# A change to a kernel

A Trainium2 kernel in Tile. Each change is traced through the code before it is run; then its result is given, and at the end why.

## The reference

~~~python
import math
import jax, jax.numpy as jnp
from jax import lax
import numpy as np
D_MODEL = 1024
BATCH = 1
SEQ = 512
DEPTH = 1
POOL_GROUPS = 4
POOL_WINDOWS = (2, 4, 8, 16)
POOL_WIDTH = D_MODEL // 2
POOL_GROUP_DIM = POOL_WIDTH // POOL_GROUPS
N_HEADS = 8
QK_NOPE_DIM = 128
QK_ROPE_DIM = 64
V_DIM = 128
Q_LORA = D_MODEL // 4
KV_LORA = D_MODEL // 8
QK_DIM = QK_NOPE_DIM + QK_ROPE_DIM
ROPE_THETA = 10000.0
Q_BLOCK = 128
D_FF = 4 * D_MODEL
EPS = 1e-6
IN_COLS = POOL_WIDTH + Q_LORA + KV_LORA + QK_ROPE_DIM + 2 * D_MODEL
SPLITS = tuple(np.cumsum([POOL_WIDTH, Q_LORA, KV_LORA, QK_ROPE_DIM, D_MODEL]).tolist())
kernel_name = "hybrid_pool_mla_gated_block"
def rmsnorm(x, g):
    xf = x.astype(jnp.float32)
    xf = xf * lax.rsqrt(jnp.mean(xf * xf, axis=-1, keepdims=True) + EPS)
    return (xf * g.astype(jnp.float32)).astype(x.dtype)
def rope(x, cos, sin):
    x1, x2 = jnp.split(x, 2, axis=-1)
    return jnp.concatenate([x1 * cos - x2 * sin, x2 * cos + x1 * sin], axis=-1)
def causal_window_mean(u, w):
    s = u.shape[1]
    cs = jnp.cumsum(u, axis=1)
    lag = jnp.pad(cs[:, : s - w], ((0, 0), (w, 0), (0, 0)))
    count = jnp.minimum(jnp.arange(1, s + 1), w).astype(jnp.float32)
    return (cs - lag) / count[None, :, None]
def pool_mixer(u, pool_w, pool_scale, w_proj):
    b, s, _ = u.shape
    ug = u.reshape(b, s, POOL_GROUPS, POOL_GROUP_DIM)
    pooled = []
    for g, w in enumerate(POOL_WINDOWS):
        ui = ug[:, :, g].astype(jnp.float32)
        pooled.append(causal_window_mean(ui, w) - ui)
    pooled = jnp.stack(pooled, axis=2).astype(u.dtype)
    mixed = jnp.einsum('bsgc,gcd->bsgd', pooled, pool_w).reshape(b, s, POOL_WIDTH)
    return (mixed * pool_scale) @ w_proj
def mla_mixer(c_q, c_kv, k_rope_in, cos, sin, g_q, w_uq, g_kv, w_ukv, w_proj):
    b, s, _ = c_q.shape
    q = (rmsnorm(c_q, g_q) @ w_uq).reshape(b, s, N_HEADS, QK_DIM)
    q_nope, q_rope = q[..., :QK_NOPE_DIM], q[..., QK_NOPE_DIM:]
    q_rope = rope(q_rope, cos[:, :, None, :], sin[:, :, None, :])
    kv = (rmsnorm(c_kv, g_kv) @ w_ukv).reshape(b, s, N_HEADS, QK_NOPE_DIM + V_DIM)
    k_nope, v = kv[..., :QK_NOPE_DIM], kv[..., QK_NOPE_DIM:]
    k_rope = rope(k_rope_in, cos, sin)
    scale = 1.0 / math.sqrt(QK_DIM)
    k_idx = jnp.arange(s)
    def block(i):
        start = i * Q_BLOCK
        qn = lax.dynamic_slice_in_dim(q_nope, start, Q_BLOCK, axis=1)
        qr = lax.dynamic_slice_in_dim(q_rope, start, Q_BLOCK, axis=1)
        sc = (jnp.einsum('bqhd,bkhd->bhqk', qn, k_nope)
              + jnp.einsum('bqhd,bkd->bhqk', qr, k_rope)).astype(jnp.float32) * scale
        q_idx = start + jnp.arange(Q_BLOCK)
        mask = k_idx[None, :] <= q_idx[:, None]
        p = jax.nn.softmax(jnp.where(mask, sc, -jnp.inf), axis=-1).astype(v.dtype)
        return jnp.einsum('bhqk,bkhd->bqhd', p, v)
    o = lax.map(block, jnp.arange(s // Q_BLOCK))
    o = jnp.transpose(o, (1, 0, 2, 3, 4)).reshape(b, s, N_HEADS * V_DIM)
    return o @ w_proj
def setup_inputs(seed: int = 0) -> dict:
    key = jax.random.key(seed)
    ks = jax.random.split(key, 24)
    L, D = DEPTH, D_MODEL
    def w(k, shape, fan_in):
        return jax.random.normal(k, shape, jnp.float32) * fan_in ** -0.5
    def gain(k, shape):
        return 1.0 + 0.01 * jax.random.normal(k, shape, jnp.float32)
    x = jax.random.normal(ks[0], (BATCH, SEQ, D), jnp.float32)
    offsets = jax.random.randint(ks[1], (BATCH, 1), 0, 1024, jnp.int32)
    positions = (jnp.arange(SEQ, dtype=jnp.int32)[None, :] + offsets).astype(jnp.int32)
    return {
        "x": x,
        "positions": positions,
        "g_mix": gain(ks[2], (L, D)),
        "w_in": w(ks[3], (L, D, IN_COLS), D),
        "b_gate": 0.01 * jax.random.normal(ks[4], (L, 2 * D), jnp.float32),
        "pool_w": w(ks[5], (L, POOL_GROUPS, POOL_GROUP_DIM, POOL_GROUP_DIM), POOL_GROUP_DIM),
        "pool_scale": gain(ks[6], (L, POOL_WIDTH)),
        "w_pool_proj": w(ks[7], (L, POOL_WIDTH, D), POOL_WIDTH),
        "g_q": gain(ks[8], (L, Q_LORA)),
        "w_uq": w(ks[9], (L, Q_LORA, N_HEADS * QK_DIM), Q_LORA),
        "g_kv": gain(ks[10], (L, KV_LORA)),
        "w_ukv": w(ks[11], (L, KV_LORA, N_HEADS * (QK_NOPE_DIM + V_DIM)), KV_LORA),
        "w_attn_proj": w(ks[12], (L, N_HEADS * V_DIM, D), N_HEADS * V_DIM),
        "w_out": w(ks[13], (L, D, D), D),
        "g_mlp": gain(ks[14], (L, D)),
        "w_mlp_in": w(ks[15], (L, D, D_FF), D),
        "w_mlp_out": w(ks[16], (L, D_FF, D), D_FF),
        "g_final": gain(ks[17], (D,)),
    }
def reference(x, positions, g_mix, w_in, b_gate, pool_w, pool_scale, w_pool_proj,
              g_q, w_uq, g_kv, w_ukv, w_attn_proj, w_out, g_mlp, w_mlp_in,
              w_mlp_out, g_final):
    half = QK_ROPE_DIM // 2
    inv_freq = ROPE_THETA ** (-jnp.arange(half, dtype=jnp.float32) / half)
    ang = positions.astype(jnp.float32)[..., None] * inv_freq
    cos = jnp.cos(ang).astype(x.dtype)
    sin = jnp.sin(ang).astype(x.dtype)
    for l in range(DEPTH):
        h = rmsnorm(x, g_mix[l])
        z = h @ w_in[l]
        u_pool, c_q, c_kv, k_rope_in, gate_a, gate_b = jnp.split(z, SPLITS, axis=-1)
        gate_a = jax.nn.sigmoid(gate_a + b_gate[l, :D_MODEL])
        gate_b = jax.nn.sigmoid(gate_b + b_gate[l, D_MODEL:])
        a = pool_mixer(u_pool, pool_w[l], pool_scale[l], w_pool_proj[l])
        bm = mla_mixer(c_q, c_kv, k_rope_in, cos, sin, g_q[l], w_uq[l], g_kv[l],
                       w_ukv[l], w_attn_proj[l])
        x = x + (gate_a * a + gate_b * bm) @ w_out[l]
        hm = rmsnorm(x, g_mlp[l])
        x = x + jnp.square(jax.nn.relu(hm @ w_mlp_in[l])) @ w_mlp_out[l]
    return rmsnorm(x, g_final)
_drawn_inputs = setup_inputs
def setup_inputs(seed=0):
    import zlib
    import numpy as np
    out = dict(_drawn_inputs(seed))
    spreads = {}
    factors = {'g_mix': 8.0,
     'b_gate': 37.645,
     'pool_scale': 39.856,
     'g_q': 41.95,
     'g_kv': 44.45,
     'g_mlp': 40.453,
     'g_final': 32.812}
    for name, (base, spread) in spreads.items():
        noise = np.random.default_rng([zlib.crc32(name.encode()), seed]).standard_normal(out[name].shape)
        drawn = base * np.exp(spread * noise) if base else spread * noise
        out[name] = __import__('jax').numpy.asarray(drawn.astype(out[name].dtype))
    for name, factor in factors.items():
        out[name] = (out[name] * factor).astype(out[name].dtype)
    return out
~~~

## The kernel

This version passes the check below. Parts that the changes do not touch are left out, as marked.

~~~python
import math
from contextlib import ExitStack
import numpy as np
import concourse.bass as bass
import concourse.tile as tile
from concourse import mybir
from concourse._compat import with_exitstack
from concourse.masks import make_identity, make_causal_mask
F32 = mybir.dt.float32
F32R = mybir.dt.float32r
I32 = mybir.dt.int32
AF = mybir.ActivationFunctionType
# ... lines 13 to 15 left out
P = 128
S = 512
D = 1024
NT = S // P
KD = D // P
NH = 8
DN = 128
DR = 64
DV = 128
QL = 256
KVL = 128
PW = 512
WINDOWS = (2, 4, 8, 16)
FF = 4096
EPS = 1e-6
SCALE = 1.0 / math.sqrt(DN + DR)
C_Q = PW
C_GA = PW + QL + KVL + DR
C_GB = C_GA + D
# ... lines 35 to 41 stand in the diff
                 w_out, g_mlp, w_mlp_in, w_mlp_out, g_final, inv_freq, inv_count, out):
    nc = tc.nc
    def pool(stack, name, bufs=1, space=None, side=None):
        kw = {} if space is None else {"space": space}
        if side is not None:
            kw["side"] = side
        return stack.enter_context(tc.tile_pool(name=name, bufs=bufs, reuse_waits="tile", **kw))
    def f32(ap):
        return ap.bitcast(F32)
    def split(src, hi, lo, lo_eng=None):
        nc.scalar.copy(hi, src)
        (lo_eng or nc.vector).tensor_tensor(out=lo, in0=src, in1=f32(hi), op=ALU.subtract)
    def mm3(acc, whi, wlo, ahi, alo, first, last):
        nc.tensor.matmul(acc, whi, ahi, start=first, stop=False)
        nc.tensor.matmul(acc, whi, alo, start=False, stop=False)
        nc.tensor.matmul(acc, wlo, ahi, start=False, stop=last)
    const = pool(ctx, "const")
    wp = pool(ctx, "wp")
    small = pool(ctx, "small", bufs=4)
    spill = ctx.enter_context(tc.tile_pool(name="spill", bufs=1, space=bass.MemoryType.DRAM))
    ident = const.tile([P, P], F32, name="ident")
# ... lines 63 to 65 left out
    bg, psc = vec[:, :2 * KD], vec[:, 2 * KD:]
    def rstd_of(ms, n, tag):
        v = small.tile([P, n], F32, name=tag + "v", tag=tag + "v")
        nc.vector.tensor_scalar_add(v, ms, EPS)
        r = small.tile([P, n], F32, name=tag + "r", tag=tag + "r")
        nc.gpsimd.tensor_tensor(out=r, in0=v, in1=neghalf[:, :n], op=ALU.pow)
        return r
    nchunk = [0]
# ... lines 74 to 82 stand in the diff
            return raw, hi, lo
        split(raw[:, :cols], hi[:, :cols], lo[:, :cols])
        return hi, lo
    def chunk(src, a, b, own=None):
        v = lambda t: t[:, :a * b].rearrange("p (a b) -> p a b", a=a)
        hi, lo = load_chunk([(v, src)], a * b, own=own)
        return v(hi), v(lo)
    w_in_v = w_in.rearrange("(k p) c -> p k c", p=P)
    x_v = x.rearrange("(t p) d -> t p d", p=P)
    def proj_t(acc, w, a_hi, a_lo, k0, k1, kn):
        whi, wlo = w
        for k in range(k0, k1):
            mm3(acc, whi[:, k, :], wlo[:, k, :], a_hi[:, k, :], a_lo[:, k, :], k == 0, k == kn - 1)
    def norm_rows(xt, t, g_bc, tmp, tag):
        junk = tmp.tile([P, D], F32, name=f"{tag}junk{t}", tag="junk", bufs=1)
        ms = small.tile([P, 1], F32, name=f"{tag}ms{t}", tag=tag + "ms")
        nc.scalar.activation(junk, xt, AF.Square, scale=1.0 / math.sqrt(D), accum_out=ms)
        r = rstd_of(ms, 1, tag)
        h = tmp.tile([P, D], F32, name=f"{tag}h{t}", tag="hrow")
        for c in range(2):
            cs = slice(c * 512, (c + 1) * 512)
            nc.vector.scalar_tensor_tensor(out=h[:, cs], in0=xt[:, cs], scalar=r, in1=g_bc[:, cs],
                                           op0=ALU.mult, op1=ALU.mult)
        return h
    def transpose_rows(h, t, hi, lo, psT, tag):
        for half in range(2):
            pt = psT.tile([P, 4, P], F32, name=f"{tag}pt{t}_{half}", tag="T")
            for j in range(4):
                k = half * 4 + j
                nc.tensor.transpose(pt[:, j, :], h[:, k * P:(k + 1) * P], ident)
            dst = (slice(None), slice(half * 4, half * 4 + 4), slice(t * P, (t + 1) * P))
            split(pt, hi[dst], lo[dst])
# ... lines 115 to 117 left out
    hp = pool(early, "hp", side="right")
    h_hi = hp.tile([P, KD, S], F32R, name="h_hi")
    h_lo = hp.tile([P, KD, S], F32R, name="h_lo")
    lat = pool(early, "lat", side="right")
    cq_hi = lat.tile([P, 2, S], F32R, name="cq_hi")
    cq_lo = lat.tile([P, 2, S], F32R, name="cq_lo")
    ckv_hi = lat.tile([P, S], F32R, name="ckv_hi")
    ckv_lo = lat.tile([P, S], F32R, name="ckv_lo")
    kr_hi = lat.tile([P, S], F32R, name="kr_hi")
    kr_lo = lat.tile([P, S], F32R, name="kr_lo")
# ... lines 128 to 133 stand in the diff
    vs, qs, hs, vw, ww = {}, {}, {}, {}, {}
    def project_w(h):
        if h % 2 == 0:
            vr = pj.tile([P, 3, DV], F32, name=f"vr{h}", tag="wr", bufs=1)[:, :2, :]
            vwh = pj.tile([P, 2 * DV], F32R, name=f"vwh{h}", tag="vwh", bufs=1)
            vwl = pj.tile([P, 2 * DV], F32R, name=f"vwl{h}", tag="vwl", bufs=1)
            nc.sync.dma_start(vr, ukv_v[:, h:h + 2, DN:])
            split(vr.rearrange("p a b -> p (a b)"), vwh, vwl)
# ... lines 142 to 147 left out
        split(wr, wh, wl)
        ww[h] = wh, wl
    def project(h):
        if h % 2 == 0:
            vwh, vwl = vw.pop(h)
            v_hi = pj.tile([P, NT, 2 * DV], F32R, name=f"vhi{h}", tag="vhi")
            v_lo = pj.tile([P, NT, 2 * DV], F32R, name=f"vlo{h}", tag="vlo")
            for t2 in range(2):
                ps = psM.tile([P, 2, 2 * DV], F32, name=f"vps{h}_{t2}", tag="mm")
                for j in range(2):
                    tok = slice((2 * t2 + j) * P, (2 * t2 + j + 1) * P)
                    a = ps[:, j, :]
                    nc.tensor.matmul(a, ckv_hi[:, tok], vwh, start=True, stop=False)
                    nc.tensor.matmul(a, ckv_hi[:, tok], vwl, start=False, stop=False)
                    nc.tensor.matmul(a, ckv_lo[:, tok], vwh, start=False, stop=True)
                ts2 = slice(2 * t2, 2 * t2 + 2)
                split(ps, v_hi[:, ts2, :], v_lo[:, ts2, :])
            pt = psT.tile([P, S], F32, name=f"qrt{h}", tag="T")
            for t in range(NT):
                nc.tensor.transpose(pt[:, t * P:(t + 1) * P], qr[:, t, h * DR:(h + 2) * DR], ident)
            for j in range(2):
                q2 = pj.tile([P, S], F32R, name=f"qst{h + j}", tag=f"qst{j}")
                mine, other = slice(j * DR, (j + 1) * DR), slice((1 - j) * DR, (2 - j) * DR)
                nc.scalar.copy(q2[mine], pt[mine])
                nc.vector.tensor_tensor(out=q2[other], in0=pt[mine], in1=f32(q2[mine]), op=ALU.subtract)
                qs[h + j] = q2
                vs[h + j] = v_hi, v_lo
        wh, wl = ww.pop(h)
# ... lines 176 to 179 left out
        ps = psM.tile([P, S], F32, name=f"qps{h}", tag="mm")
        proj_t(ps, (wh, wl), cq_hi, cq_lo, 0, 2, 2)
        nc.scalar.mul(q_hi, ps, SCALE)
        nc.vector.scalar_tensor_tensor(out=q_lo, in0=ps, scalar=SCALE, in1=f32(q_hi),
                                       op0=ALU.mult, op1=ALU.subtract)
        ps = psM.tile([P, S], F32, name=f"kps{h}", tag="mm")
        mm3(ps, wh[:, 2, :], wl[:, 2, :], ckv_hi, ckv_lo, True, True)
        split(ps, k_hi, k_lo)
        hs[h] = q_hi, q_lo, k_hi, k_lo
    with ExitStack() as pre:
# ... lines 190 to 195 left out
        tmp = pool(nrm, "tmp", bufs=2)
        pre.enter_context(tc.manual_schedule(engines=ENGINES))
        pos_i = tb.tile([P, NT], I32, name="pos_i")
        frq = tb.tile([P, 32], F32, name="frq")
        xs = [tmp.tile([P, D], F32, name=f"x{t}", tag="xt", bufs=4) for t in range(NT)]
        g_bc = tmp.tile([P, D], F32, name="g_bc", tag="g_bc", bufs=1)
# ... lines 202 to 206 left out
        nc.sync.dma_start(frq, inv_freq.partition_broadcast(P))
        nc.sync.dma_start(g_bc, g_mix.partition_broadcast(P))
# ... lines 209 to 211 left out
        lw = [(lv(hi), lv(lo)) for _, hi, lo in lraw]
        for t in (2, 3):
            nc.sync.dma_start(xs[t], x_v[t])
        nc.sync.dma_start(gl_bc[:, :QL], g_q.partition_broadcast(P))
        nc.sync.dma_start(gl_bc[:, QL:], g_kv.partition_broadcast(P))
        nc.sync.dma_start(vrow[:2 * KD, :], b_gate.rearrange("(k p) -> k p", p=P))
        nc.sync.dma_start(vrow[2 * KD:, :], pool_scale.rearrange("(k p) -> k p", p=P))
        nc.sync.dma_start(icnt, inv_count.partition_broadcast(P))
        wz = tmp.tile([P, 512], F32, name="wz", tag="wz", bufs=1)
# ... lines 221 to 224 left out
        make_identity(nc, ident)
        make_causal_mask(nc, mask, mask_val=-3.0e38)
        ck, sk, cq, sq = (tb.tile([P, NT, 2, 32], F32, name=n) for n in ("ck", "sk", "cq", "sq"))
        def rotary_tables():
            pos_f = tb.tile([P, NT], F32, name="pos_f")
            nc.vector.tensor_copy(pos_f, pos_i)
            ang = tb.tile([P, NT, 32], F32, name="ang")
            for t in range(NT):
# ... lines 233 to 271 left out
        def latents_mm(t, ks, passes):
            if t not in lat_ps:
                lat_ps[t] = psM.tile([P, 512], F32, name=f"lat{t}", tag="mm"), []
            ps, done = lat_ps[t]
            tok = slice(t * P, (t + 1) * P)
            for k in ks:
                whi, wlo = lw[k // 2]
# ... lines 279 to 283 left out
        def latents_end(t):
            ps = lat_ps.pop(t)[0]
            junk = tmp1.tile([P, QL], F32, name=f"ljunk{t}", tag="ljunk", bufs=1)
            ms = small.tile([P, 2], F32, name=f"lms{t}", tag="lms")
            nc.scalar.activation(junk, ps[:, :QL], AF.Square, scale=1.0 / math.sqrt(QL), accum_out=ms[:, 0:1])
            nc.scalar.activation(junk[:, :KVL], ps[:, QL:QL + KVL], AF.Square,
                                 scale=1.0 / math.sqrt(KVL), accum_out=ms[:, 1:2])
# ... lines 291 to 306 left out
        def latents_t(t):
            tok = slice(t * P, (t + 1) * P)
            pt = psS.tile([P, 4, P], F32, name=f"lpt{t}", tag="S")
# ... lines 310 to 314 left out
        def square(t):
            junk = tmp.tile([P, D], F32, name=f"n1junk{t}", tag="junk", bufs=1)
# ... lines 317 to 319 left out
        def scale_rows(t, r):
            h = tmp.tile([P, D], F32, name=f"n1h{t}", tag="hrow")
            for c in range(2):
                cs = slice(c * 512, (c + 1) * 512)
# ... lines 324 to 326 left out
        def lat_hi(c):
            raw, hi, _ = lraw[c]
            nc.scalar.copy(hi[:, :2 * LAT], raw[:, :2 * LAT])
        def lat_lo(c, eng):
            raw, hi, lo = (t[:, :2 * LAT] for t in lraw[c])
# ... lines 332 to 334 left out
        def pool_in(g):
            ps = psM.tile([P, S], F32, name=f"u{g}", tag="mm")
            whi, wlo = W.pop(("u", g))
# ... lines 338 to 371 left out
        def q_rotary(t):
            whi, wlo = qw[0]
            tok = slice(t * P, (t + 1) * P)
            ps = psS.tile([P, 512], F32, name=f"qrps{t}", tag="S")
            for k in range(2):
# ... lines 377 to 379 left out
                nc.tensor.matmul(ps, cq_lo[:, k, tok], whi[:, c], start=False, stop=k == 1)
# ... lines 381 to 383 left out
            cb = cq[:, t].rearrange("p a b -> p (a b)").unsqueeze(1).to_broadcast([P, NH, DR])
            nc.vector.tensor_mul(t1.rearrange("p h a b -> p h (a b)"), ps.rearrange("p (h c) -> p h c", h=NH), cb)
            for a in range(2):
                sb = sq[:, t, a, :].unsqueeze(1).to_broadcast([P, NH, 32])
                nc.vector.tensor_mul(t2[:, :, a, :], psv[:, :, 1 - a, :], sb)
            nc.gpsimd.tensor_tensor(out=qr[:, t, :], in0=t1.rearrange("p h a b -> p (h a b)"),
                                    in1=t2.rearrange("p h a b -> p (h a b)"), op=ALU.add)
        pp_v = w_pool_proj.rearrange("(k p) c -> p k c", p=P)
        sgs = {}
        def load_a(d):
            W["a", d] = chunk(w_in_v[:, :, C_GA + d * P:C_GA + (d + 1) * P], KD, P)
        def load_p(d):
            W["p", d] = chunk(pp_v[:, :, 2 * d * P:2 * (d + 1) * P], 4, 2 * P)
        def gate_a(d):
            wc = W.pop(("a", d))
            ps = psM.tile([P, S], F32, name=f"ga{d}", tag="mm")
            proj_t(ps, wc, h_hi, h_lo, 0, KD, KD)
# ... lines 401 to 403 left out
        def pool_proj(d):
            c = slice(d % 2 * P, (d % 2 + 1) * P)
            pa = psM.tile([P, S], F32, name=f"pa{d}", tag="mm")
            proj_t(pa, [w[:, :, c] for w in W["p", d // 2]], mx_hi, mx_lo, 0, 4, 4)
# ... lines 408 to 417 left out
        for _ in range(NWARM):
            nc.tensor.matmul(warm, wz[:, :P], wz, start=True, stop=True)
        rot = rotary_tables()
        C = [(2 * c, 2 * c + 1) for c in range(4)]
        HH, LH, HL = (0,), (1,), (2,)
        next(rot)
        r0 = square(0)
        next(rot)
        h0 = scale_rows(0, r0)
        r1 = square(1)
        next(rot)
        transpose_rows(h0, 0, h_hi, h_lo, psT, "n1")
        next(rot)
        lat_hi(0)
        latents_mm(0, C[0], HH)
# ... lines 433 to 436 left out
        latents_mm(0, C[0], LH)
        latents_mm(0, C[1], HH)
        lat_hi(2)
        transpose_rows(h1, 1, h_hi, h_lo, psT, "n1")
        latents_mm(0, C[1], LH)
        latents_mm(0, C[0], HL)
# ... lines 443 to 445 left out
        latents_mm(0, C[2], HH + LH)
        latents_mm(1, C[0] + C[1], HH)
        latents_mm(0, C[1], HL)
        r2 = square(2)
        latents_mm(1, C[0], LH + HL)
        latents_mm(0, C[3], HH + LH)
        latents_mm(0, C[2], HL)
        next(rot)
        r3 = square(3)
        h2 = scale_rows(2, r2)
        latents_mm(0, C[3], HL)
        latents_mm(1, C[1], LH + HL)
        next(rot)
        transpose_rows(h2, 2, h_hi, h_lo, psT, "n1")
        h3 = scale_rows(3, r3)
        for _ in rot:
            pass
        latents_mm(1, C[2] + C[3], HH + LH + HL)
        latents_end(0)
        transpose_rows(h3, 3, h_hi, h_lo, psT, "n1")
        latents_mm(2, C[0] + C[1], HH + LH + HL)
        latents_end(1)
        latents_mm(2, C[2] + C[3], HH + LH + HL)
        latents_t(0)
        latents_mm(3, C[0] + C[1], HH + LH + HL)
# ... lines 471 to 473 left out
        latents_mm(3, C[2] + C[3], HH + LH + HL)
        load_u(1)
        latents_end(3)
        pv = psT.tile([P, 20], F32, name="pv", tag="T")
        nc.tensor.transpose(pv, vrow, ident[:20, :20])
        nc.vector.tensor_copy(vec, pv)
# ... lines 480 to 510 stand in the diff
        mixer.close()
# ... lines 512 to 533 stand in the diff
        pool_proj(7)
    mid, heads = ExitStack(), ExitStack()
    oh = pool(heads, "oh")
    o_hi = oh.tile([P, NH, S], F32R, name="o_hi")
    o_lo = oh.tile([P, NH, S], F32R, name="o_lo")
    with ExitStack() as att:
        at = pool(att, "at", bufs=2)
# ... lines 541 to 547 left out
        def scores(h, i):
            q_hi, q_lo, k_hi, k_lo = hs[h]
            q2 = qs[h]
            tok = slice(i * P, (i + 1) * P)
            n = (i + 1) * P
            nn = max(n, 2 * P)
            ps = psS.tile([P, S], F32, name=f"s{h}_{i}", tag="S")
            a = ps[:, :nn]
            nc.tensor.matmul(a, q_hi[:, tok], k_hi[:, :nn], start=True, stop=False)
            nc.tensor.matmul(a, q_hi[:, tok], k_lo[:, :nn], start=False, stop=False)
            nc.tensor.matmul(a, q_lo[:, tok], k_hi[:, :nn], start=False, stop=False)
            nc.tensor.matmul(a, q2[:, tok], kr_hi[:, :nn], start=False, stop=False)
            nc.tensor.matmul(a, q2[:, tok], kr_lo[:, :nn], start=False, stop=True)
            nc.vector.tensor_add(ps[:, tok], ps[:, tok], mask)
            nm = small.tile([P, 1], F32, name=f"nm{h}_{i}", tag="nm")
            nc.vector.tensor_reduce(out=nm, in_=ps[:, :n], axis=AX.X, op=ALU.max, negate=True)
            pr = at.tile([P, n], F32, name=f"p{h}_{i}", tag=f"pr{i}", bufs=1)
            sm = small.tile([P, 1], F32, name=f"sm{h}_{i}", tag="sm")
            nc.scalar.activation(pr, ps[:, :n], AF.Exp, bias=nm, accum_out=sm)
            rs = small.tile([P, 1], F32, name=f"rs{h}_{i}", tag="rs")
# ... lines 568 to 570 left out
        def weights_t(h, i):
            p_hi, p_lo = ps_of[h]
            pr = pr_of.pop((h, i))
            tok = slice(i * P, (i + 1) * P)
            pt = psT.tile([P, NT, P], F32, name=f"ptr{h}_{i}", tag="T")
            for j in range(i + 1):
                nc.tensor.transpose(pt[:, j, :], pr[:, j * P:(j + 1) * P], ident)
            m = min(i + 1, 3)
            split(pt[:, :m, :], p_hi[:, :m, tok], p_lo[:, :m, tok])
            if i == 3:
                split(pt[:, 3, :], p_hi[:, 2, P:2 * P], p_lo[:, 2, P:2 * P])
        def values(h):
            p_hi, p_lo = ps_of.pop(h)
            hs.pop(h)
            v_hi, v_lo = vs[h]
            hv = slice((h % 2) * DV, (h % 2 + 1) * DV)
            po = psM.tile([P, S], F32, name=f"po{h}", tag="mm")
            for j in range(NT):
                q0 = min(j, 2) * P
                a, b = (p[:, j, q0:] if j < 3 else p[:, 2, :2 * P] for p in (p_hi, p_lo))
                mm3(po[:, q0:], v_hi[:, j, hv], v_lo[:, j, hv], a, b, j == 0, j == NT - 1)
            split(po, o_hi[:, h, :], o_lo[:, h, :])
        def gate_b():
            load = lambda d: chunk(w_in_v[:, :, C_GB + d * P:C_GB + (d + 1) * P], KD, P)
            nxt = load(0)
            for d in range(KD):
                wc = nxt
                ps = psM.tile([P, S], F32, name=f"gb{d}", tag="mm")
                for k in range(KD):
                    proj_t(ps, wc, h_hi, h_lo, k, k + 1, KD)
                    if k == 3 and d + 1 < KD:
                        nxt = load(d + 1)
                    if k == KD - 1:
                        gb = at.tile([P, S], F32, name=f"gbs{d}", tag="gbs", bufs=1)
                        nc.scalar.copy(gb, ps)
                        nc.sync.dma_start(gB[:, d, :], gb)
                    yield
        steps = gate_b()
        def fill(n):
            for _ in range(n):
                next(steps)
        for h in range(NH):
# ... lines 613 to 618 stand in the diff
            if h:
                values(h - 1)
            weights_tiles(h)
            weights_t(h, 0)
            scores(h, 3)
# ... lines 624 to 627 left out
            fill(2 if h + 1 < NH else 5)
            weights_t(h, 3)
            fill(2)
        values(NH - 1)
        fill(5)
# ... lines 633 to 641 stand in the diff
    yp = pool(mid, "yp", side="right")
    y_hi = yp.tile([P, KD, S], F32R, name="y_hi")
    y_lo = yp.tile([P, KD, S], F32R, name="y_lo")
    with ExitStack() as post:
        tmp = pool(post, "tmp3", bufs=2)
        ap_v = w_attn_proj.rearrange("(k p) c -> p k c", p=P)
        for d in range(KD):
            wc = chunk(ap_v[:, :, d * P:(d + 1) * P], KD, P)
            gb = tmp.tile([P, S], F32, name=f"gbl{d}", tag="gbl")
            nc.sync.dma_start(gb, gB[:, d, :])
            ya = tmp.tile([P, S], F32, name=f"yal{d}", tag="yal")
            nc.sync.dma_start(ya, yA[:, d, :])
            sg = tmp.tile([P, S], F32, name=f"sgb{d}", tag="sgb")
            nc.scalar.activation(sg, gb, AF.Sigmoid, bias=bg[:, KD + d:KD + d + 1])
            ps = psM.tile([P, S], F32, name=f"bm{d}", tag="mm")
            proj_t(ps, wc, o_hi, o_lo, 0, KD, KD)
            y = tmp.tile([P, S], F32, name=f"y{d}", tag="y")
# ... lines 659 to 664 stand in the diff
    def rows_mm(acc, a_hi, a_lo, w_hi, w_lo, first, last, again=False):
        nc.tensor.matmul(acc, a_hi, w_hi, start=first, stop=False, skip_group_check=again)
# ... lines 667 to 688 stand in the diff
            tok = slice(t * P, (t + 1) * P)
            xr = tmp.tile([P, 512], F32, name=f"xr{c}_{t}", tag="xr")
            nc.sync.dma_start(xr, x_v[t][:, cs])
            acc = psM.tile([P, 512], F32, name=f"wo{c}_{t}", tag="mm")
            for k in range(KD):
                whi, wlo = wo[c, k // 2]
                rows_mm(acc, y_hi[:, k, tok], y_lo[:, k, tok], whi[:, k % 2, :], wlo[:, k % 2, :], k == 0, k == KD - 1)
                if c == 0 and t == NT - 1 and k % 2:
                    load_out(1, k // 2)
# ... lines 698 to 723 stand in the diff
    def pair_of(raw):
        npair[0] += 1
        hi = wp.tile([P, 1024], F32R, name=f"xhi{npair[0]}", tag="whi", bufs=4)
# ... lines 727 to 760 stand in the diff
            row = xa[:, t, cs]
# ... lines 762 to 768 stand in the diff
        def end():
            r = small.tile([P, 1], F32, name=f"fr{t}", tag="fr")
            nc.gpsimd.tensor_tensor(out=r, in0=v, in1=neghalf[:, 0:1], op=ALU.pow)
            nc.vector.tensor_scalar_mul(o[:, 512:], o[:, 512:], r)
            nc.sync.dma_start(out[t * P:(t + 1) * P, 512:], o[:, 512:])
            nc.scalar.activation(o[:, :512], o[:, :512], AF.Copy, scale=r)
            nc.sync.dma_start(out[t * P:(t + 1) * P, :512], o[:, :512])
        return piece, end
    def add(dst, src, op=ALU.add):
        nc.vector.tensor_tensor(out=dst, in0=dst, in1=src, op=op)
    def down(q):
        f0, last = q * FFG, q == NG - 1
        B = {}
        for name, kh, c in (("11", 0, 0), ("12", 0, 1), ("22", 1, 1), ("21", 1, 0)):
            for h in range(2):
                k = f0 + kh * HALF + 2 * h
                B[name, h] = w2_v[:, k:k + 2, c * 512:(c + 1) * 512]
# ... lines 786 to 792 stand in the diff
                nc.gpsimd.dma_start(X[name, h].rearrange("p (a b) -> p a b", a=2), B[src, h], accum_op=ALU.add)
        fetch("11")
        fetch("12")
        plus("12", "22")
        fetch("22")
        fetch("21")
        banks, ws = {}, {}
        steps = (("1", A11, "11", "12"), ("7", S3, "12", None), ("5", S1, "11", "22"), ("3", S4, "22", None),
                 ("6", S2, "11", "21"), ("2", A12, "21", None), ("4", A22, "11", None))
        def prepare(i):
            ws[i] = [pair_of(X[steps[i][2], h]) for h in range(2)]
            if steps[i][3]:
# ... lines 805 to 813 stand in the diff
            if onto:
                acc = banks[onto]
            else:
                acc = banks[name] = [ps.tile([P, 512], F32, name=f"P{name}_{q}_{t}", tag=tag) for t in range(2)]
            w = ws.pop(i)
            for h in range(2):
                for t in range(2):
                    for j in (2 * h, 2 * h + 1):
                        one(acc[t], form, t, j, w, slice(0, 512), bool(onto))
            return acc
        def into(dst, acc, op=ALU.add):
            for t in range(2):
                add(dst[:, t, :], acc[t], op)
        def set_or_add(dst, acc):
            for t in range(2):
                if q == 0:
                    nc.scalar.copy(dst[:, t, :], acc[t])
                else:
                    add(dst[:, t, :], acc[t])
        prepare(0)
        prepare(1)
        p1 = product(0)
        if last:
            into(C[1, 0], p1)
        else:
# ... lines 839 to 849 stand in the diff
            into(C[2, 1], p5)
        else:
            set_or_add(V5, p5)
        prepare(4)
        p3 = product(3, onto="5" if last else None)
        into(C[1, 1], p3)
        prepare(5)
        p6 = product(4, onto="1" if last else None)
        if last:
            into(C[1, 1], p6, ALU.subtract)
            into(C[2, 1], p6, ALU.subtract)
        else:
            into(U, p6)
        prepare(6)
        if last:
            into(C[2, 0], p6)
        p2 = product(5, onto=None if last else "1")
        if not last:
# ... lines 868 to 874 stand in the diff
            done[t][1]()
        for t in (0, 1):
            done[t][0](0, slice(512, 1024), None)
        w = ws.pop(6)
        for t in range(2):
            for n, cs in enumerate((slice(0, 512),) if t == 0 else (slice(0, 256), slice(256, 512))):
                bank = psM.tile([P, 512], F32, name=f"P4_{q}_{t}_{n}", tag="mm")
                for j in range(HALF):
                    one(bank, A22, t, j, w, cs, False)
                done[t][0](1 + n, cs, bank[:, cs])
            done[t][1]()
    def flush():
# ... lines 887 to 904 stand in the diff
_INS = ["x", "positions", "g_mix", "w_in", "b_gate", "pool_w", "pool_scale", "w_pool_proj", "g_q",
        "w_uq", "g_kv", "w_ukv", "w_attn_proj", "w_out", "g_mlp", "w_mlp_in", "w_mlp_out", "g_final"]
def kernel(**inputs):
    import concourse.bacc as bacc
    from concourse.bass_utils import run_bass_kernel_spmd
# ... lines 910 to 914 left out
    for name in _INS:
        a = np.ascontiguousarray(inputs[name])
        give(f"in_{name}", a[0] if name != "g_final" else a)
    half = DR // 2
    give("inv_freq", (10000.0 ** (-np.arange(half) / half)).astype(np.float32))
    give("inv_count", (1.0 / np.arange(1, 17)).astype(np.float32))
    args.append(nc.dram_tensor("out_0", (S, D), F32, kind="ExternalOutput").ap())
# ... lines 922 to 924 left out
    return r.results[0]["out_0"].reshape(1, S, D)
~~~

## The check

Each version is built for the chip and then run in the instruction-level simulator with its race detector on. The run must end, and the outputs must be finite and agree with the reference within bounds. A version can fail by a data race, a semaphore race, a deadlock, NaN or inf, wrong values, a read of memory that it has not written, or a refusal by the build. The simulator fills memory that was never written with NaN and refuses most reads of bytes that still belong to an earlier tile. Tile gives a tile its slot at its first write; tiles of one tag take their slots in the order in which the code first writes them, while other ready work may be reordered; a deadlock over slots is found when the kernel is built.

## Change 1, to the kernel above

~~~diff
--- before.py
+++ after.py
@@ -35,7 +35,7 @@
 LAT = QL + KVL + DR
 FFG = 8
 NWARM = 4
-NX = 6
+NRAW = 4
 @with_exitstack
 def block_kernel(ctx: ExitStack, tc: tile.TileContext, x, positions, g_mix, w_in, b_gate,
                  pool_w, pool_scale, w_pool_proj, g_q, w_uq, g_kv, w_ukv, w_attn_proj,
@@ -74,9 +74,9 @@
     def load_chunk(srcs, cols, parts=False, own=None):
         n = nchunk[0]
         nchunk[0] += 1
-        raw = wp.tile([P, 1024], F32, name=f"raw{n}", tag="raw", bufs=4)
-        hi = (own or wp).tile([P, 1024], F32R, name=f"whi{n}", tag="whi", bufs=3 if own else 4)
-        lo = (own or wp).tile([P, 1024], F32R, name=f"wlo{n}", tag="wlo", bufs=3 if own else 4)
+        raw = wp.tile([P, 1024], F32, name=f"raw{n}", tag="raw", bufs=NRAW)
+        hi = (own or wp).tile([P, 1024], F32R, name=f"whi{n}", tag="whi", bufs=4)
+        lo = (own or wp).tile([P, 1024], F32R, name=f"wlo{n}", tag="wlo", bufs=4)
         for view, src in srcs:
             nc.sync.dma_start(view(raw), src)
         if parts:
@@ -128,6 +128,27 @@
     qr = lat.tile([P, NT, NH * DR], F32, name="qr")
     yA = spill.tile([P, KD, S], F32, name="yA")
     gB = spill.tile([P, KD, S], F32, name="gB")
+    w1_v = w_mlp_in.rearrange("(k p) c -> p k c", p=P)
+    NG = FF // P // FFG
+    HALF = FFG // 2
+    QB = {"11": (0, 0), "12": (1, 0), "21": (0, 1), "22": (1, 1)}
+    def block(q, name):
+        kh, fh = QB[name]
+        c = (q * FFG + fh * HALF) * P
+        return w1_v[:, kh * 4:kh * 4 + 4, c:c + HALF * P]
+    sums = {(q, n): spill.tile([P, 4, HALF * P], F32, name=f"S{n}_{q}") for q in range(NG) for n in (1, 3, 2, 4)}
+    def sum_copies():
+        for q in range(NG):
+            for n, b in ((1, "21"), (3, "11"), (2, "11"), (4, "12")):
+                nc.sync.dma_start(sums[q, n], block(q, b))
+                yield
+    def sum_adds():
+        for q in range(NG):
+            for n in (1, 3, 2, 4):
+                src = block(q, "22") if n == 1 else block(q, "21") if n == 3 else sums[q, 1 if n == 2 else 2]
+                nc.gpsimd.dma_start(sums[q, n], src, accum_op=ALU.add)
+                yield
+    copies, adds = sum_copies(), sum_adds()
     psT = pool(early, "psT", bufs=2, space=bass.MemoryType.PSUM)
     psM = pool(early, "psM", bufs=4, space=bass.MemoryType.PSUM)
     psS = pool(early, "psS", bufs=2, space=bass.MemoryType.PSUM)
@@ -480,31 +501,40 @@
         nrm.close()
         tmp2 = pool(mixer, "tmp2", bufs=2)
         pool_in(0)
+        next(copies)
         latents_t(2)
         nc.sync.dma_start(praw, pool_w.rearrange("g c d -> c g d"))
         load_u(2)
         pool_in(1)
+        next(copies)
         latents_t(3)
         pool_diff(0)
         load_u(3)
         pool_in(2)
+        next(copies)
         pool_diff(1)
         load_a(0)
         split(praw, pw_hi, pw_lo)
         pool_in(3)
+        next(copies)
         q_rotary_w()
         load_a(1)
         gate_a(0)
+        next(copies)
+        next(adds)
         pool_diff(2)
         q_rotary(0)
         q_rotary(1)
         load_a(2)
         gate_a(1)
+        next(copies)
         pool_diff(3)
         q_rotary(2)
         q_rotary(3)
         load_a(3)
         gate_a(2)
+        next(copies)
+        next(adds)
         load_p(0)
         for g in range(4):
             pool_mix(g)
@@ -512,22 +542,29 @@
         pj = pool(early, "pj", bufs=2, side="right")
         load_a(4)
         gate_a(3)
+        next(copies)
         pool_proj(0)
         load_p(1)
         pool_proj(1)
         load_a(5)
         gate_a(4)
+        next(copies)
+        next(adds)
         pool_proj(2)
         load_a(6)
         gate_a(5)
+        next(copies)
         pool_proj(3)
         load_p(2)
         load_a(7)
         gate_a(6)
+        next(copies)
+        next(adds)
         project_w(0)
         pool_proj(4)
         load_p(3)
         gate_a(7)
+        next(copies)
         project(0)
         pool_proj(5)
         pool_proj(6)
@@ -613,6 +650,9 @@
             if h + 1 < NH:
                 project_w(h + 1)
             scores(h, 0)
+            next(adds)
+            if h < 4:
+                next(copies)
             scores(h, 1)
             fill(3)
             scores(h, 2)
@@ -633,9 +673,8 @@
     early.close()
     keep = pool(ctx, "keep", side="right")
     xa = keep.tile([P, NT, D], F32, name="xa")
-    m_hi = keep.tile([P, KD, S], F32R, name="m_hi")
-    m_lo = keep.tile([P, KD, S], F32R, name="m_lo")
-    g2 = keep.tile([P, D], F32, name="g2", tag="g")
+    mb_hi = keep.tile([P, 3, 4, 256], F32R, name="mb_hi")
+    mb_lo = keep.tile([P, 3, 4, 256], F32R, name="mb_lo")
     psM = pool(ctx, "psM3", bufs=6, space=bass.MemoryType.PSUM)
     psT_stack = ExitStack()
     psT = pool(psT_stack, "psT3", bufs=2, space=bass.MemoryType.PSUM)
@@ -659,6 +698,8 @@
             nc.vector.tensor_mul(y, sg, ps)
             nc.vector.tensor_add(y, y, ya)
             split(y, y_hi[:, d, :], y_lo[:, d, :])
+            if d % 2 == 0:
+                next(adds)
     heads.close()
     norm = ExitStack()
     tmp = pool(norm, "tmp4", bufs=2)
@@ -667,22 +708,35 @@
         nc.tensor.matmul(acc, a_hi, w_lo, start=False, stop=False, skip_group_check=again)
         nc.tensor.matmul(acc, a_lo, w_hi, start=False, stop=last, skip_group_check=again)
     wo_v = w_out.rearrange("(k p) c -> p k c", p=P)
-    w1_v = w_mlp_in.rearrange("(k p) c -> p k c", p=P)
     w2_v = w_mlp_out.rearrange("(k p) c -> p k c", p=P)
+    g2 = tmp.tile([P, D], F32, name="g2", tag="g2", bufs=1)
     nc.sync.dma_start(g2, g_mlp.partition_broadcast(P))
+    mT = tmp.tile([P, KD, S], F32, name="mT", tag="mT", bufs=1)
     wp2 = pool(norm, "wp2")
     order = ExitStack()
     order.enter_context(tc.manual_schedule(engines=ENGINES))
     hrow, wo, up_w = {}, {}, {}
     def load_out(c, k2):
         wo[c, k2] = chunk(wo_v[:, 2 * k2:2 * k2 + 2, c * 512:(c + 1) * 512], 2, 512)
-    NG = FF // P // FFG
-    HALF = FFG // 2
-    ff_order = [q * FFG + j + k * HALF for q in range(NG) for j in range(HALF) for k in range(2)]
-    def load_up(ff, own=None):
-        up_w[ff] = chunk(w1_v[:, :, ff * P:(ff + 1) * P], KD, P, own=own)
+    def load_form(q, d, name, own=None):
+        src = sums[q, int(name[1])] if name[0] == "S" else block(q, name[1:])
+        up_w[q, d, name] = chunk(src[:, :, d * 256:(d + 1) * 256], 4, 256, own=own)
+    M = {n: (mb_hi[:, i], mb_lo[:, i]) for i, n in enumerate(("B11", "B21", "B22"))}
+    def transpose_norm(t):
+        for half in range(2):
+            pt = psT.tile([P, 4, P], F32, name=f"n2pt{t}_{half}", tag="T")
+            for j in range(4):
+                k = half * 4 + j
+                nc.tensor.transpose(pt[:, j, :], hrow[t][:, k * P:(k + 1) * P], ident)
+            ks, tok = slice(half * 4, half * 4 + 4), slice(t * P, (t + 1) * P)
+            name = f"B{half + 1}{t // 2 + 1}"
+            if name != "B12":
+                hi, lo = (v[:, :, t % 2 * P:(t % 2 + 1) * P] for v in M[name])
+                split(pt, hi, lo)
+            nc.scalar.copy(mT[:, ks, tok], pt)
     for k2 in range(4):
         load_out(0, k2)
+    first = [(d, n) for d in range(2) for n in ("A11", "A12")]
     for c in range(2):
         cs = slice(c * 512, (c + 1) * 512)
         for t in range(NT):
@@ -698,26 +752,51 @@
             nc.vector.tensor_add(xa[:, t, cs], xr, acc)
             if c == 1:
                 if t:
-                    transpose_rows(hrow[t - 1], t - 1, m_hi, m_lo, psT, "n2")
+                    transpose_norm(t - 1)
                 hrow[t] = norm_rows(xa[:, t, :], t, g2, tmp, "n2")
-                if t < 3:
-                    load_up(ff_order[t], own=wp2)
+                load_form(0, *first[t], own=wp2)
     mid.close()
-    def up_mm(w, ps, tok):
-        proj_t(ps[:, tok], w, m_hi[:, :, tok], m_lo[:, :, tok], 0, KD, KD)
-    lo_t, hi_t = slice(0, 256), slice(256, 512)
-    first = [(up_w.pop(f), psM.tile([P, S], F32, name=f"up{f}", tag="mm")) for f in ff_order[:3]]
-    up_mm(*first[0], lo_t)
-    up_mm(*first[1], lo_t)
-    transpose_rows(hrow[3], 3, m_hi, m_lo, psT, "n2")
-    up_mm(*first[2], lo_t)
-    for f in range(3):
-        up_mm(*first[f], hi_t)
+    mf = pool(ctx, "mf", side="right")
+    t_hi = mf.tile([P, 4, 4, 256], F32R, name="t_hi")
+    t_lo = mf.tile([P, 4, 4, 256], F32R, name="t_lo")
+    M.update({f"T{i + 1}": (t_hi[:, i], t_lo[:, i]) for i in range(4)})
+    def up_mm(q, d, name, form, acc, fresh=False):
+        whi, wlo = up_w.pop((q, d, name))
+        bhi, blo = M[form]
+        for j in range(2):
+            js = slice(j * P, (j + 1) * P)
+            for k in range(4):
+                for n, (w, b) in enumerate(((whi, bhi), (whi, blo), (wlo, bhi))):
+                    nc.tensor.matmul(acc[:, j, :], w[:, k, js], b[:, k, :], start=fresh and k + n == 0,
+                                     stop=k == 3 and n == 2, skip_group_check=not fresh)
+    def bank(name, ps=psM, tag="mm"):
+        return ps.tile([P, 2, 256], F32, name=name, tag=tag)
+    def start_up(q, d, ps=psM, tag="mm"):
+        a = bank(f"a{q}_{d}", ps, tag)
+        up_mm(q, d, "A11", "B11", a, fresh=True)
+        b = bank(f"b{q}_{d}")
+        nc.scalar.copy(b, a)
+        return a, b
+    ab = [start_up(0, 0), start_up(0, 1)]
+    transpose_norm(3)
+    for d in range(2):
+        up_mm(0, d, "A12", "B21", ab[d][0])
+    B = {f"B{k + 1}{c + 1}": mT[:, 4 * k:4 * k + 4, c * 256:(c + 1) * 256] for k in range(2) for c in range(2)}
+    tf = [tmp.tile([P, 4, 256], F32, name=f"tf{i}", tag="tf") for i in range(4)]
+    nc.vector.tensor_sub(tf[0], B["B11"], B["B12"])
+    split(tf[0], *M["T1"])
+    nc.vector.scalar_tensor_tensor(out=tf[1], in0=tf[0], scalar=-1.0, in1=B["B22"], op0=ALU.mult, op1=ALU.subtract)
+    split(tf[1], *M["T2"])
+    nc.vector.tensor_sub(tf[2], B["B22"], B["B12"])
+    split(tf[2], *M["T3"])
+    nc.vector.scalar_tensor_tensor(out=tf[3], in0=tf[1], scalar=-1.0, in1=B["B21"], op0=ALU.mult, op1=ALU.subtract)
+    split(tf[3], *M["T4"])
     order.close()
     norm.close()
     psT_stack.close()
     psU = pool(ctx, "psU", bufs=2, space=bass.MemoryType.PSUM)
-    A21, A11, S3, S1, S2, S4, A22, A12 = range(8)
+    A11, S3, S1, S2, A22, A12 = range(1, 7)
+    A21 = S4 = 0
     rp = pool(ctx, "rp", side="right")
     fp = pool(ctx, "fp")
     npair = [0]
@@ -727,34 +806,67 @@
         lo = wp.tile([P, 1024], F32R, name=f"xlo{npair[0]}", tag="wlo", bufs=4)
         split(raw, hi, lo)
         return [t.rearrange("p (a b) -> p a b", a=2) for t in (hi, lo)]
-    U, V5, V7 = (fp.tile([P, 2, 512], F32, name=n) for n in ("U", "V5", "V7"))
+    U, V5 = (fp.tile([P, 2, 512], F32, name=n, tag=n) for n in ("U", "V5"))
     C = {(1, c): xa[:, 2:4, c * 512:(c + 1) * 512] for c in range(2)}
     C.update({(2, c): xa[:, 0:2, c * 512:(c + 1) * 512] for c in range(2)})
-    forms, F_of = {}, {}
-    def up_end(ff, ps):
-        q, j, k = ff // FFG, ff % FFG % HALF, ff % FFG // HALF
-        if k == 0:
-            F_of[q, j] = fp.tile([P, 8, 256], F32, name=f"F{q}_{j}", tag="F", bufs=1)
-        F = F_of[q, j]
-        a = F[:, 6 * k:6 * k + 2, :].rearrange("p a b -> p (a b)")
-        nc.scalar.activation(a, ps, AF.Relu)
-        nc.scalar.activation(a, a, AF.Square)
-        if k:
-            F_of.pop((q, j))
-            nc.vector.tensor_sub(F[:, S1, :], F[:, A21, :], F[:, A22, :])
-            nc.vector.tensor_tensor(out=F[:, 2:6, :].rearrange("p (a b) c -> p a b c", b=2)[:, :, 0, :],
-                                    in0=F[:, 0:6, :].rearrange("p (a b) c -> p a b c", b=3)[:, :, 0, :],
-                                    in1=F[:, A11, :].unsqueeze(1).to_broadcast([P, 2, 256]), op=ALU.subtract)
-            nc.vector.tensor_add(F[:, S4, :], F[:, A12, :], F[:, S2, :])
-            r_hi = rp.tile([P, 7, 256], F32R, name=f"rhi{q}_{j}", tag="rhi", bufs=HALF)
-            r_lo = rp.tile([P, 7, 256], F32R, name=f"rlo{q}_{j}", tag="rlo", bufs=HALF)
-            split(F[:, 1:, :], r_hi, r_lo)
-            forms[q, j] = r_hi, r_lo
-    for n in range(3):
-        up_end(ff_order[n], first[n][1])
-    def finish(t):
+    forms = {}
+    def up(q, d):
+        F = fp.tile([P, 7, 2, 256], F32, name=f"F{q}_{d}", tag="F", bufs=1)
+        r_hi = rp.tile([P, 7, 2, 256], F32R, name=f"rhi{q}_{d}", tag="rhi", bufs=2)
+        r_lo = rp.tile([P, 7, 2, 256], F32R, name=f"rlo{q}_{d}", tag="rlo", bufs=2)
+        forms[q, d] = r_hi, r_lo
+        def need(*names):
+            for n in names:
+                if (q, d, n) not in up_w:
+                    load_form(q, d, n)
+        def relu2(slot, src, sign=1.0):
+            nc.scalar.activation(F[:, slot], src, AF.Relu, scale=sign)
+            nc.scalar.activation(F[:, slot], F[:, slot], AF.Square)
+        def pairs(a, b):
+            split(F[:, a:b], r_hi[:, a:b], r_lo[:, a:b])
+        if q:
+            need("A11")
+            a, b = start_up(q, d, psU, "up")
+        else:
+            a, b = ab[d]
+        need("S1")
+        e = bank(f"e{q}_{d}", psU, "up")
+        up_mm(q, d, "S1", "T1", e, fresh=True)
+        e_sb = F[:, S1]
+        nc.scalar.copy(e_sb, e)
+        need("S2")
+        up_mm(q, d, "S2", "T2", b)
+        c = bank(f"c{q}_{d}")
+        nc.scalar.copy(c, b)
+        if q:
+            need("A12")
+            up_mm(q, d, "A12", "B21", a)
+        relu2(A21, a)
+        need("S3")
+        up_mm(q, d, "S3", "T3", c)
+        v = bank(f"d{q}_{d}")
+        nc.scalar.copy(v, c)
+        need("S4")
+        up_mm(q, d, "S4", "B22", b)
+        nc.vector.tensor_add(F[:, A12], e_sb, c)
+        nc.vector.tensor_add(F[:, A11], e_sb, b)
+        relu2(A12, F[:, A12], -1.0)
+        relu2(A11, F[:, A11])
+        pairs(A11, A11 + 1)
+        need("A22")
+        up_mm(q, d, "A22", "T4", v)
+        relu2(A22, v, -1.0)
+        flat = F.rearrange("p f j c -> p f (j c)")
+        nc.vector.tensor_sub(flat[:, S1], flat[:, A21], flat[:, A22])
+        nc.vector.tensor_tensor(out=flat[:, S3:S2 + 1:2], in0=flat[:, 0:S1 + 1:3],
+                                in1=flat[:, A11].unsqueeze(1).to_broadcast([P, 2, 512]), op=ALU.subtract)
+        nc.vector.tensor_add(flat[:, S4], flat[:, A12], flat[:, S2])
+        pairs(S3, S2 + 1)
+        pairs(S4, S4 + 1)
+        pairs(A22, A12 + 1)
+    def finish(t, gf):
         ms = small.tile([P, 4], F32, name=f"fms{t}", tag="fms")
-        o = wp.tile([P, D], F32, name=f"fo{t}", tag="raw", bufs=4)
+        o = wp.tile([P, D], F32, name=f"fo{t}", tag="raw", bufs=NRAW)
         v = small.tile([P, 1], F32, name=f"fv{t}", tag="fv")
         nc.vector.memset(v, EPS)
         def piece(n, cs, acc):
@@ -762,7 +874,7 @@
             if acc is not None:
                 nc.vector.tensor_add(row, row, acc)
             width = cs.stop - cs.start
-            junk = fp.tile([P, 512], F32, name=f"fjunk{t}_{n}", tag="F", bufs=1)
+            junk = fp.tile([P, 512], F32, name=f"fjunk{t}_{n}", tag="U")
             nc.scalar.activation(junk[:, :width], row, AF.Square, scale=1.0 / math.sqrt(D), accum_out=ms[:, n:n + 1])
             nc.vector.tensor_mul(o[:, cs], row, gf[:, cs])
             nc.vector.tensor_add(v, v, ms[:, n:n + 1])
@@ -786,7 +898,9 @@
         X = {}
         def fetch(name):
             for h in range(2):
-                X[name, h] = fp.tile([P, 1024], F32, name=f"X{name}_{q}_{h}", tag="X", bufs=NX)
+                own = (name, h) == ("11", 0)
+                X[name, h] = (fp if own else wp).tile([P, 1024], F32, name=f"X{name}_{q}_{h}",
+                                                      tag="X" if own else "raw", bufs=1 if own else NRAW)
                 nc.sync.dma_start(X[name, h].rearrange("p (a b) -> p a b", a=2), B[name, h])
         def plus(name, src):
             for h in range(2):
@@ -805,9 +919,9 @@
                 plus(steps[i][2], steps[i][3])
         def one(acc, fi, t, j, w, cs, again):
             ts = slice(t * P, (t + 1) * P)
-            r_hi, r_lo = forms[q, j]
+            r_hi, r_lo = forms[q, j // 2]
             w_hi, w_lo = w[j // 2]
-            rows_mm(acc[:, cs], r_hi[:, fi - 1, ts], r_lo[:, fi - 1, ts], w_hi[:, j % 2, cs], w_lo[:, j % 2, cs],
+            rows_mm(acc[:, cs], r_hi[:, fi, j % 2, ts], r_lo[:, fi, j % 2, ts], w_hi[:, j % 2, cs], w_lo[:, j % 2, cs],
                     j == 0 and not again, j == HALF - 1, again)
         def product(i, onto=None, ps=psM, tag="mm"):
             name, form = steps[i][:2]
@@ -839,11 +953,8 @@
             set_or_add(U, p1)
         prepare(2)
         p7 = product(1)
-        if last:
-            into(C[2, 1], p7)
-            into(C[2, 0], p7, ALU.subtract)
-        else:
-            set_or_add(V7, p7)
+        into(C[2, 1], p7)
+        into(C[2, 0], p7, ALU.subtract)
         prepare(3)
         p5 = product(2, ps=psU if last else psM, tag="up" if last else "mm")
         if last:
@@ -868,7 +979,9 @@
             into(C[1, 0], p2)
             into(C[2, 0], product(6))
             return
-        done = {t: finish(t) for t in range(NT)}
+        gf = fp.tile([P, D], F32, name="gf", tag="F", bufs=1)
+        nc.sync.dma_start(gf, g_final.partition_broadcast(P))
+        done = {t: finish(t, gf) for t in range(NT)}
         for t in (2, 3):
             done[t][0](0, slice(512, 1024), None)
             done[t][0](1, slice(0, 512), p2[t - 2])
@@ -887,18 +1000,12 @@
         for t in range(2):
             add(C[1, 1][:, t, :], U[:, t, :], ALU.subtract)
             add(C[1, 1][:, t, :], V5[:, t, :])
-            add(U[:, t, :], V7[:, t, :], ALU.subtract)
             add(C[2, 0][:, t, :], U[:, t, :])
             add(C[2, 1][:, t, :], U[:, t, :], ALU.subtract)
             add(C[2, 1][:, t, :], V5[:, t, :])
-    gf = keep.tile([P, D], F32, name="gf", tag="g")
-    nc.sync.dma_start(gf, g_final.partition_broadcast(P))
     for q in range(NG):
-        for ff in ff_order[max(q * FFG, 3):(q + 1) * FFG]:
-            load_up(ff)
-            ps = psU.tile([P, S], F32, name=f"up{ff}", tag="up")
-            up_mm(up_w.pop(ff), ps, slice(0, S))
-            up_end(ff, ps)
+        for d in range(2):
+            up(q, d)
         if q == NG - 1:
             flush()
         down(q)
~~~

### Trace

1. Hunks in order.
   - NX becomes NRAW = 4, and load_chunk's `own` bufs go from 3 to 4.
   - New DRAM tiles `sums` are filled by generators `copies` (sync) and `adds` (gpsimd, accumulating), advanced through the early, head and post phases.
   - keep loses m_hi, m_lo and g2 and gains mb_hi, mb_lo.
   - g2 moves to tmp4, where mT is added, and load_form and transpose_norm replace load_up and transpose_rows.
   - up_mm, bank, start_up and the T1..T4 tiles build a seven-product up projection.
   - The form indices are renumbered, up(q, d) replaces up_end, and F becomes [P,7,2,256].
   - fjunk moves to tag U, the X tiles mostly move to tag raw, V7 goes away, and gf moves to tag F.

2. Are all sums produced before use? copies: pool_in 0..3 gives 4, gate_a 0..7 gives 8, heads 0..3 give 4, total 16. adds: gate_a 0, 2, 4, 6 give 4, eight heads give 8, even d gives 4, total 16. Both generators have NG*4 = 16 yields. The first add follows five copies, and each later add trails its copy. An add for n=2 reads `sums[q, 1]`, and n=4 reads `sums[q, 2]`, both added earlier in the order 1, 3, 2, 4. Accumulating DMAs are issued from GpSimd in fp32, which the Trainium skill's DMA page requires (accumulate is SWDGE only). Tile orders the tile accesses. Closed.

3. Is the algebra right? S1 = A21+A22, S3 = A11+A21, S2 = A11+S1, S4 = A12+S2. T1 = B11-B12, T2 = -T1-B22, T3 = B22-B12, T4 = -T2-B21. Intended: a = A11·B11 + A12·B21 = C11.
   b = A11·B11 + S2·T2 + S4·B22 = C12 - e with e = S1·T1, so `e_sb, b` sums to C12.
   c = A11·B11 + S2·T2 + S3·T3, and e + c = -C22, handled by `relu2(A12, F[:, A12], -1.0)`. v = c + A22·T4 = -C21, again sign -1.
   The slots match the old meaning: A21 is f-half 0 with the low tokens, A11 f-half 0 high, A22 f-half 1 low, A12 f-half 1 high. As intended, the algebra holds.

4. Index renumbering: S3, S1, S2 = 2, 3, 4. `flat[:, S3:S2 + 1:2]` is slots 2, 4 and `flat[:, 0:S1 + 1:3]` is slots 0, 3, as before. S4 overwrites slot 0 after A21's last read. The split ranges 1, 2..4, 0 and 5..6 cover all seven. `forms[q, j // 2]` with `j % 2` matches d*256 columns. Nothing wrong.

5. PSUM accumulation in up_mm. A bank is `[P, 2, 256]` F32: 2*256*4 = 2048 bytes, exactly one bank. The loop is over j outermost, and the flag is `start=fresh and k + n == 0`, with no j in it. Does each j restart the same bank?
   Hand run of start_up(0, 0), fresh:
   - j=0, k=0, n=0: start=True, columns 0..255 written, their bits set. The eleven others accumulate, giving A11·B11 for j=0.
   - j=1, k=0, n=0: start=True again. The Trainium skill's PSUM page says a first_mm matmul clears the bits, not the data, over the whole 2 KiB bank times the written quadrants, then sets the written columns. So the bits of columns 0..255 become clear and those of 256..511 set. The data of j=0 stays.
   Reading now is harmless: `nc.scalar.copy(b, a)` gets the right values in both halves.

6. Is `a` accumulated onto afterwards? Yes: `up_mm(0, d, "A12", "B21", ab[d][0])` with fresh False, so start is False throughout. j=0, k=0, n=0: the bits of columns 0..255 are clear, so this matmul overwrites. The A11·B11 part of that half is lost, and the remaining eleven add onto the first product. The result for j=0 is A12·B21 alone. For j=1 the bits are set, so A11·B11 + A12·B21 is right.
   Does anything in between set the bits of columns 0..255? Between the two calls come the ScalarE copy, which reads a, other ScalarE and VectorE work, and transposes and matmuls in other tiles' banks. By the same page, engine writes never change the bits. So `relu2(A21, a)` takes a wrong C11 for half of the 256 features.

7. Later trips: with q=1..3 `start_up(q, d, psU, "up")` does the same fresh call, and `up_mm(q, d, "A12", "B21", a)` follows in the same tile. All eight (q, d) trips lose the A11·B11 term of j=0. The F slot A21 then feeds S1, S3, S2, S4. The lost term is half the contraction (512 of 1024), so the error is of the order of the value itself, and g_mlp is about 40. No tolerance for fp32 results would cover it.

8. Do the seeded banks b, c, v work? They are written by ScalarE copy and then accumulated without start, so they need bits set. The banks of psM3 last held bm or wo products, [P,512] with one start over all columns: all set. A bank that held q=0's `a` gets its lower bits back through the A12 pass. Half-clear banks otherwise stay in psU for a and e, always restarted. The seeds hold, so the damage is confined to a. `e` is only read after its fresh call, so e is right.

9. Slots: with tag raw at 4, X11's second half, both X12 and the first X22 fill it. The next X22 waits for X12's split in prepare(1), which needs gpsimd adds and whi and wlo slots. X21 follows the same way. No cycle shows. tf has 2 slots: tf[2] takes tf[0]'s, tf[3] takes tf[2]'s once split, as Tile allocates from a free pool while tf[1] is still an input. fjunk on tag U begins after flush's last use of U. gf on tag F follows the last up's F.

10. V7's removal: q by q `into(C[2, 1], p7)` and the subtraction from C[2, 0] give the totals that flush formed through U - V7. Equal up to rounding.

11. PSUM count: psM3 6 + psU 2 = 8 banks. The `own` bufs of 4 match four first forms. SBUF totals cannot be formed from the lines printed.

12. Weighing: no build refusal, race or cycle appears in the printed lines. The fault met on every schedule is the second start in one bank in step 5, followed by accumulation in step 6. It gives finite values with a missing term. Forecast: the run ends and the output disagrees with the reference.

Verdict before the run: it gives wrong values (chance of passing: 14 in 100).

### Result

The version gave wrong values.

~~~text
output 0 (1, 512, 1024): relative error 2.768e-01 (under 2e-2 is asked for); farthest at (0, 26, 234): -17.131349563598633 for 47.20386505126953
~~~

## Trying a fix

Steps 5 to 7 found it: in `up_mm` the second start clears the first half's written bits, so `A12` overwrites `A11·B11`. Only `A21`, low tokens, is damaged; the farthest element, (0, 26, 234) with token index 26, is a low token, and finite relative error 2.768e-01 fits.

~~~diff
--- before.py
+++ after.py
@@ -768,6 +768,6 @@
             for k in range(4):
                 for n, (w, b) in enumerate(((whi, bhi), (whi, blo), (wlo, bhi))):
-                    nc.tensor.matmul(acc[:, j, :], w[:, k, js], b[:, k, :], start=fresh and k + n == 0,
-                                     stop=k == 3 and n == 2, skip_group_check=not fresh)
+                    nc.tensor.matmul(acc[:, j, :], w[:, k, js], b[:, k, :], start=fresh and j + k + n == 0,
+                                     stop=k == 3 and n == 2, skip_group_check=not fresh or j > 0)
     def bank(name, ps=psM, tag="mm"):
         return ps.tile([P, 2, 256], F32, name=name, tag=tag)
~~~

One start now clears the bank; the first matmul of `j` = 1 finds clear bits and overwrites, and both halves end with set bits, so `A12` adds. That half has no start of its own, so it carries the same group mark as the kernel's other such matmuls; its values and written bits are still checked. No tile or count changes. The risks are the group bookkeeping and a hidden fault in a seeded bank; both look small. Chance of passing: 88 in 100.

The patched version passed the check.

The pass confirms that the second start was the fault, and the patch cures it; the patched version was not run on a chip. "Only `A21`, low tokens, is damaged" is too narrow: slots `S1`, `S3`, `S2` and `S4` are computed from it. The added `or j > 0` gives up the group check for the second half of each fresh bank. No other printed place needs mending.

## Why change 1 failed

The deciding rule is on the Trainium skill's PSUM page, measured on trn2: a first matmul clears the written-bits, not the data, of its 2 KiB bank over the quadrants it writes. A chip would therefore compute wrong numbers too, without an error. Before the change, the first up tiles also had two starts per bank, but each half was finished before the other began and was never added to again; the later tiles had one start.

The trace in hindsight. Steps 5 and 6 decided it. Step 7's count recomputes: NG = 32/8 = 4, times two d, gives eight trips.

Step 8 errs in "Half-clear banks otherwise stay in psU for a and e": for q ≥ 1 the A12 pass on `a` sets columns 0 to 255 again, so of these two only e's bank stays half clear. Its finding that the seeds of b, c and v hold stands.

The patched version's pass supports the forecast that the algebra, the `sums` traffic and the slots in steps 2, 3, 4, 9 and 10 hold under this check. Step 11 left the SBUF total open; the build accepted it.

To carry over. When a PSUM bank is filled in column parts, check that no matmul with the start flag into the same bank and quadrants comes between the first matmul of another part and the last addition to that part, because each start clears the written-bits of the whole bank in the quadrants it writes. Giving the start flag only to the first matmul into the bank, as the patch does, is one way to keep to this.
